# A change to a kernel

A Trainium2 kernel in raw Bass. Each change is traced through the code before it is run; then its result is given, and at the end why.

## The inputs

From the reference program:

~~~python
D_MODEL = 1024
BATCH = 1
SEQ = 256
DEPTH = 1
HEAD_DIM = 64
N_FOX_HEADS = 8
N_DSA_HEADS = 8
N_IDX_HEADS = 4
IDX_DIM = 64
TOPK_MAX = 256
Q_BLOCK = 128
N_BUCKETS = 32
MAX_DISTANCE = 128
D_FF = 4 * D_MODEL
EPS = 1e-6
FOX_W = N_FOX_HEADS * HEAD_DIM
DSA_W = N_DSA_HEADS * HEAD_DIM
SPLIT_SIZES = [
    FOX_W, FOX_W, FOX_W,
    N_FOX_HEADS,
    DSA_W, DSA_W, DSA_W,
    N_IDX_HEADS * IDX_DIM,
    IDX_DIM,
    N_IDX_HEADS,
    D_MODEL, D_MODEL,
]
D_IN = int(sum(SPLIT_SIZES))
SPLIT_POINTS = [int(v) for v in np.cumsum(SPLIT_SIZES)[:-1]]
DEPTH_2 = 2
CHUNK = 64
MEM_LEN = 256
N_A_LAYERS = DEPTH_2 // 2
N_B_LAYERS = DEPTH_2 - N_A_LAYERS
MEM_HEADS = 4
MEM_HEAD_DIM = 64
MEM_W = MEM_HEADS * MEM_HEAD_DIM
MAIN_W = D_MODEL - MEM_W
CONV_W = MAIN_W
CONV_K = 3
DIFF_HEAD_DIM = 64
DIFF_HEADS = MAIN_W // (2 * DIFF_HEAD_DIM)
DIFF_QK = DIFF_HEADS * DIFF_HEAD_DIM
ROPE_DIM = DIFF_HEAD_DIM // 4
ROPE_THETA = 500000.0
D_FF_2 = 4 * D_MODEL
SUBLN_EPS = 1e-5
def setup_inputs(seed=0):
    out = dict(first_inputs(seed))
    for name, value in second_inputs(seed + 1).items():
        if name != "x":
            out[name + "_2"] = value
    return out
def setup_inputs(seed=0):
    import zlib
    import numpy as np
    out = dict(_drawn_inputs(seed))
    spreads = {}
    factors = {'g_norm1': 3.106,
     'b_forget': 4.674,
     'g_norm2': 2.995,
     'norm_mlp_2': 4.221,
     'b_q_norm_2': 8.0,
     'b_lam_2': 3.909,
     'b_subln_2': 8.0,
     'kv_norm_2': 6.675,
     'k_norm_2': 8.0,
     'mem_norm_2': 8.0,
     'mem_q_norm_2': 8.0,
     'mem_k_norm_2': 8.0}
    for name, (base, spread) in spreads.items():
        noise = np.random.default_rng([zlib.crc32(name.encode()), seed]).standard_normal(out[name].shape)
        drawn = base * np.exp(spread * noise) if base else spread * noise
        out[name] = __import__('jax').numpy.asarray(drawn.astype(out[name].dtype))
    for name, factor in factors.items():
        out[name] = (out[name] * factor).astype(out[name].dtype)
    return out
~~~

## The kernel

This version passes the check below. Parts that the changes do not touch are left out, as marked.

~~~python
from contextlib import ExitStack
import numpy as np
import concourse.bass as bass
from concourse import mybir
F32 = mybir.dt.float32
F32R = mybir.dt.float32r
ALU = mybir.AluOpType
ACT = mybir.ActivationFunctionType
AX = mybir.AxisListType
P = 128
T = 256
TT = T // P
D = 1024
KT = D // P
HD = 64
# ... lines 16 to 33 left out
V_C, V_ADA, V_G1, V_G2, V_GF, V_MIX, V_MLP, V_KV, V_MEM = 0, 8, 56, 64, 72, 80, 96, 112, 120
V_CONV, V_SUBLN, V_BQ, V_K, V_MQ, V_MK = 128, 146, 147, 148, 149, 151
VEC_ROWS2 = 25
RING = 4
AHEAD = 3
# ... lines 39 to 44 stand in the diff
        cols = src.rearrange("(k p) n -> p k n", p=P)
        pieces = pieces or [(0, col, 256)]
        units.append(("N", name, [(at, cols[:, :, c:c + width]) for at, c, width in pieces], user))
    def k_unit(name, src, row, col, user=None):
        rows = src[row:row + 512, col:col + 512].rearrange("(k p) n -> p k n", p=P)
        units.append(("K", name, [(0, rows)], user))
    def mlp(name, up, down):
# ... lines 52 to 82 left out
    for c, user in ((MAIN_W, "a"), (2 * MAIN_W, "v"), (0, "v")):
# ... lines 84 to 98 left out
N_MEM, N_IDX, N_FOX, N_GF, N_DSA, N_GD, N_BR, N_OUT, N_MLP0 = 0, 4, 6, 12, 16, 22, 26, 30, 34
N_QM0, N_CONV, N_O0, N_MLP1, N_K, N_Q, N_V, N_O1, N_MLP2 = 66, 67, 76, 80, 112, 115, 119, 122, 126
N_UNITS = 158
# ... lines 102 to 114 left out
class Count:
    def __init__(self):
        self.n, self.turn, self.per = 0, None, 0
    def up(self, k=1):
        self.n += k
        return self.now()
    def now(self, off=0):
        v = self.n + off
        return v if self.turn is None else self.turn * self.per + v
    def enter(self, turn, per):
        self.turn, self.per, self.entered = turn, per, self.n
    def leave(self, turns):
        assert self.n - self.entered == self.per, (self.n - self.entered, self.per)
        self.n = self.entered + self.per * turns
        self.turn = None
def host_tables():
    t = np.arange(P)
    ident = np.eye(P, dtype=np.float32)
    ones = np.ones((P, P), np.float32)
# ... lines 134 to 138 left out
    half = 8
# ... lines 140 to 155 left out
    buckets = np.zeros((33, 384), np.float32)
    buckets[bucket, np.arange(384)] = dist >= 0
    buckets[32] = np.where(dist >= 0, 0, MASKED)
    return {"consts": consts, "chunks": chunks, "rope": rope, "buckets": buckets}
# ... lines 160 to 170 stand in the diff
            emptied[user] += 1
            order.append((user, emptied[user]))
        evac_value.append(emptied[user] if user else None)
    misc_no = {name: i for i, name in enumerate(MISC)}
    power_no = {name: i for i, name in enumerate(POWERS)}
    spread_no = {name: i for i, name in enumerate(SPREAD)}
# ... lines 177 to 183 left out
    with ctx:
        def sb(name, shape, dt=F32):
            return ctx.enter_context(nc.sbuf_tensor(name, shape, dt))
        def sem(name):
            return ctx.enter_context(nc.semaphore(name))
        w_raw = sb("w_raw", [P, RING, 2048])
        w_hi = sb("w_hi", [P, RING, 2048], F32R)
        w_lo = sb("w_lo", [P, RING, 2048], F32R)
        xT = sb("xT", [P, KT, T])
        h_hi = sb("h_hi", [P, KT, T], F32R)
        h_lo = sb("h_lo", [P, KT, T], F32R)
        u_hi = sb("u_hi", [P, KT, T], F32R)
        u_lo = sb("u_lo", [P, KT, T], F32R)
# ... lines 197 to 199 left out
        big = sb("big", [P, 16, T])
        head_bias = sb("head_bias", [P, HEADS, 384])
        idx = sb("idx", [P, 384])
        probs = sb("probs", [P, 2, 512])
        probsT = sb("probsT", [P, 2, 512])
        y_tok = sb("y_tok", [P, TT, 512])
        mem_k = sb("mem_k", [P, 2, 2, T])
        mem_v = sb("mem_v", [P, 2, TT, MEM_W])
        consts = sb("consts", [P, 4 * P])
        vec = sb("vec", [P, 2 * P])
        ada = sb("ada", [P, 48])
        gs = sb("gs", [P, 2, KT])
        root = sb("root", [P, root_columns])
        f_low = sb("f_low", [P, T])
        stat = sb("stat", [P, 96])
        top8 = sb("top8", [P, 2, 8])
        minus_half = sb("minus_half", [P, 1])
        rel = sb("rel", [P, 8])
# ... lines 218 to 224 stand in the diff
        qi, ki = v_tok[:, 0, :].rearrange("p (a n) -> p a n", a=2), v_tok[:, 1, 0:T]
        f_cum, rows, f_raw = y_tok[:, 0, 0:T], y_tok[:, 0, T:2 * T], y_tok[:, 1, 0:T]
        buckets, bias_row = probsT[:, 0, 0:384], probsT[:, 1, 0:384]
        toeplitz = big[:, 8:16, :]
        cosT, sinT, perm = big[:, 6, :], big[:, 7, :], big[:, 8, 0:P]
        lam_in = big[:, 9, :].rearrange("p (a d) -> p a d", a=4)
        diff_v = flat(big, 0, 6).rearrange("p (t n) -> p t n", t=TT)
        diff_q = big[:, 10:16, :]
        chunk_mask = head_bias[:, 4, :]
# ... lines 234 to 236 left out
        S_MEM, S_WI, S_MAX, S_NMAX, S_SUM, S_INV, S_DOT, S_LAM, S_NLAM = 0, 8, 16, 20, 24, 32, 36, 38, 40
        S_DMAX, S_DNMAX, S_DSUM, S_DINV, S_OSS, S_ORSTD = 44, 52, 60, 68, 76, 80
        bank = [ctx.enter_context(nc.psum_tensor(f"bank{i}", [P, 512], F32)) for i in range(8)]
        lin, acc, ps_ada, ps_misc = bank[0:2], bank[2:6], bank[6], bank[7]
# ... lines 241 to 247 stand in the diff
        hi_w, lo_w, unit_done, evac_a, evac_v = (sem(s) for s in ("hi_w", "lo_w", "unit_done", "evac_a", "evac_v"))
        fresh_ready, fresh_hi, fresh_lo = sem("fresh_ready"), sem("fresh_hi"), sem("fresh_lo")
        chain_v, chain_a, chain_g = sem("chain_v"), sem("chain_a"), sem("chain_g")
        misc_full, misc_read = sem("misc_full"), sem("misc_read")
# ... lines 252 to 257 stand in the diff
        qk_normed, rope_cos, rope_done = (sem(s) for s in ("qk_normed", "rope_cos", "rope_done"))
        f_in, f_exp, f_ln, f_ready, sel_ready, f_bc, f_copied, fox_bias = (sem(s) for s in (
            "f_in", "f_exp", "f_ln", "f_ready", "sel_ready", "f_bc", "f_copied", "fox_bias"))
        idx_mm, idx_relu, idx_added, picked, dsa_bias = (sem(s) for s in (
            "idx_mm", "idx_relu", "idx_added", "picked", "dsa_bias"))
        score_mm, score_max, exp_done, turned, turned_copied, y_turned, y_copied = (sem(s) for s in (
            "score_mm", "score_max", "exp_done", "turned", "turned_copied", "y_turned", "y_copied"))
        branch_done, half_done = sem("branch_done"), sem("half_done")
        lam_dots, lam_exp = sem("lam_dots"), sem("lam_exp")
        d_score, d_max, d_exp, mixed, d_turned, d_copied, o_copied, o_sq, o_var, o_rstd, o_scaled = (sem(s) for s in (
            "d_score", "d_max", "d_exp", "mixed", "d_turned", "d_copied", "o_copied", "o_sq", "o_var", "o_rstd", "o_scaled"))
# ... lines 269 to 291 stand in the diff
                for n in range(n0, n0 + 6):
                    load_unit(n)
                with sp.Fori(0, MLP_LOOPS) as turn:
                    for k in range(BODY):
                        n = n0 + 6 + k
                        is_up = k % 4 < 2
                        step = 2 + k // 4 if is_up else 1 + k // 4
                        at = sp.snap(turn * 1024 + (512 * step + 256 * (k % 2))) if is_up else sp.snap(turn * 2 + step)
                        free = sp.snap(turn * BODY + (n - RING + 1))
                        sp.wait_ge(lo_w, free)
                        if is_up:
                            sp.dma_start(slot_view(n, 0, 256), up_cols[:, :, bass.ds(at, 256)])\
                                .then_inc(raw_full[n % RING], 16)
                        else:
                            c0 = 512 * (k % 2)
                            sp.dma_start(w_raw[:, n % RING, :].rearrange("p (j k n) -> p j k n", j=1, k=4),
                                         down_rows[:, bass.ds(at, 1), :, c0:c0 + 512]).then_inc(raw_full[n % RING], 16)
                for n in range(n0 + 30, n0 + 32):
                    load_unit(n)
            sp.dma_start(consts[:, :], tables["consts"]).then_inc(consts_in, 16)
            sp.dma_start(mem_tok, vectors["mem"].rearrange("(t p) d -> p t d", p=P)).then_inc(mem_in, 16)
            sp.wait_ge(filled, 1)
            at = 0
            for name, count in (("c", 8), ("b_ada", 48), ("g_norm1", 8), ("g_norm2", 8), ("g_final", 8),
                                ("norm_mix", 16), ("norm_mlp", 16), ("kv_norm", 8), ("mem_norm", 8)):
                sp.dma_start(rows[at:at + count, 0:P], vectors[name].rearrange("(r p) -> r p", p=P)).then_inc(rows_in, 16)
                at += count
            sp.dma_start(rows[0:18, P:2 * P], vectors["a_conv"].rearrange("(r p) -> r p", p=P)).then_inc(rows_in, 16)
            sp.dma_start(rows[18:19, P:2 * P], vectors["b_subln"].rearrange("(r p) -> r p", p=P)).then_inc(rows_in, 16)
            at = 19
            for name, count in (("b_q_norm", 1), ("k_norm", 1), ("mem_q_norm", 2), ("mem_k_norm", 2)):
                for side in range(2):
# ... lines 324 to 357 stand in the diff
            load_mlp(N_MLP1, w["w_up"][0], w["w_down"][0])
            sp.dma_start(flat(big, 6, 9)[:, 0:2 * T + P], tables["rope"]).then_inc(late_in, 16)
            sp.dma_start(big[:, 9, :], vectors["b_lam"].partition_broadcast(P)).then_inc(late_in, 16)
            sp.dma_start(chunk_mask, tables["chunks"]).then_inc(late_in, 16)
            for n in range(N_K, N_MLP2):
                load_unit(n)
            load_mlp(N_MLP2, w["w_up"][1], w["w_down"][1])
            for tt in range(TT):
                sp.wait_ge(out_copied, 2 * tt + 2)
                sp.dma_start(out.rearrange("(t p) d -> p t d", p=P)[:, tt, :], out_tok[:, tt, :]).then_inc(y_out, 16)
            sp.wait_ge(y_out, 32)
        @block.tensor
        def _(pe):
            pairs = Count()
            def mm(dst, lhsT, rhs, start, stop):
                return pe.matmul(dst, lhsT, rhs, start=start, stop=stop, skip_group_check=True)
# ... lines 374 to 376 left out
            def start_unit(n, turn):
                pe.wait_ge(lo_w, n + 1 if turn is None else turn * BODY + (n + 1))
                if before[n]:
                    user, value = before[n]
                    pe.wait_ge(evac_a if user == "a" else evac_v, value if turn is None else turn * 4 + value)
            def product(n, hi, lo, first_tile=0, banks=None, start=True, turn=None, bank_order=False, job=None):
                start_unit(n, turn)
                banks = banks or [lin[lin_bank[n]]]
                kts, nts = (KT, 2) if units[n][0] == "N" else (4, 4)
                wh = w_hi[:, n % RING, :].rearrange("p (k n) -> p k n", k=kts)
                wl = w_lo[:, n % RING, :].rearrange("p (k n) -> p k n", k=kts)
                order = [(kt, nt) for kt in range(kts) for nt in range(nts)]
                if bank_order:
                    order = [(kt, 2 * b + i) for b in range(nts // 2) for kt in range(kts) for i in range(2)]
                for kt, nt in order:
                    if job is not None and kt % 2 == 0 and nt == 0:
                        pe.wait_ge(fresh_lo, job + kt // 2 + 1)
                    for i, (a, b) in enumerate(((wh, hi), (wh, lo), (wl, hi))):
                        last = mm(banks[nt // 2][:, (nt % 2) * T:(nt % 2) * T + T], a[:, kt, nt * P:nt * P + P],
                                  b[:, first_tile + kt, :], start and kt == 0 and nt % 2 == 0 and i == 0, kt == kts - 1 and i == 2)
                    if bank_order and kt == kts - 1 and nt == 1:
                        last.then_inc(half_done, 1)
                last.then_inc(unit_done, 1)
            def product_tok(n, hi, lo):
                start_unit(n, None)
                wh = w_hi[:, n % RING, :].rearrange("p (k n) -> p k n", k=KT)
                wl = w_lo[:, n % RING, :].rearrange("p (k n) -> p k n", k=KT)
                for kt in range(KT):
                    for tt in range(TT):
                        for i, (a, b) in enumerate(((hi, wh), (lo, wh), (hi, wl))):
                            last = mm(lin[lin_bank[n]][:, tt * T:tt * T + T], a[:, kt, tt * P:tt * P + P], b[:, kt, :],
# ... lines 408 to 420 stand in the diff
                    into_misc(f"sum{s}")
                pe.wait_ge(sq_ready, 4 * (s - 1) + q + 1)
                for i in range(2):
                    for tt in range(TT):
                        last = mm(ps_misc[:, tt:tt + 1], probs[:, q % 2, i * T + tt * P:i * T + tt * P + P], ones[:, 0:1],
                                  q == 0 and i == 0 and tt == 0, q == 3 and i == 1)
                last.then_inc(misc_full if q == 3 else sq_used, 1)
# ... lines 428 to 436 left out
            def qk_squares(name, n):
                into_misc("qk." + name)
                pe.wait_ge(evac_a, evac_value[n])
# ... lines 440 to 456 left out
            def rotate(name, src):
                into_misc("rope." + name)
                pe.wait_ge(qk_normed, qk_no["qk." + name] + 1)
                mm(ps_misc[:, :], perm, src, True, True).then_inc(misc_full, 1)
            def to_T(dst_banks, src, sem_done, wait_q=None):
# ... lines 462 to 476 left out
            def attention(name, n_pairs, q_tile, k_tile, values, blocks, span, filler):
                scores(q_tile(0), k_tile(0), span)
                for g in range(n_pairs):
# ... lines 480 to 492 left out
                    for odd in range(2):
                        pe.wait_ge(turned_copied, 2 * G + odd + 1)
                        for tt in range(TT):
                            mine = [(s, c0) for t, s, c0 in blocks if t == tt]
                            for i, (s, c0) in enumerate(mine):
                                at = (2 * odd + tt) * HD
                                last = mm(ps_misc[:, at:at + HD], probsT[:, odd, c0:c0 + P], values(2 * g + odd, s),
# ... lines 500 to 502 left out
            pe.wait_ge(rows_in, 16 * 19)
            pe.transpose(ps_misc[:, 0:P], rows[:, 0:P], ident)
            pe.transpose(ps_misc[:, P:2 * P], rows[:, P:2 * P], ident).then_inc(misc_full, 1)
# ... lines 506 to 538 stand in the diff
                if n == 5:
                    into_misc("wi")
                    pe.wait_ge(evac_a, evac_value[4])
                    for tt in range(TT):
                        last = pe.transpose(ps_misc[:, tt * P:tt * P + P], f_raw[:, tt * P:tt * P + P], ident)
                    last.then_inc(misc_full, 1)
                if n == 6:
                    pe.wait_ge(evac_a, evac_value[5])
# ... lines 547 to 553 left out
                if n == 8:
# ... lines 555 to 557 left out
                    for h in range(HEADS):
                        last = mm(acc[h // 2][:, (h % 2) * T:(h % 2) * T + T], head_bias[:, h, 0:P], f_cum, True, True)
                        if h % 2:
                            last.then_inc(f_bc, 1)
                if n == 9:
# ... lines 563 to 586 stand in the diff
            to_T(acc[0:2], y_tok, y_turned, lambda q: pe.wait_ge(branch_done, q + 1))
            pe.wait_ge(fresh_ready, J_MERGED)
            product(N_BR + 2, u_hi, u_lo, 4, acc[0:2], job=J_DSA)
            pe.wait_ge(branch_done, 4)
            product(N_BR + 3, u_hi, u_lo, 4, acc[2:4])
# ... lines 592 to 596 left out
            def mlp(n0, s, job_h, job_u):
                def up(n, turn=None, job=None):
                    product(n, h_hi, h_lo, turn=turn, job=job)
                    product(n + 1, h_hi, h_lo, turn=turn)
# ... lines 601 to 699 left out
            pe.wait_ge(evac_a, evac_value[N_V + 2])
# ... lines 701 to 730 left out
            for tt in range(TT):
                for q in range(2):
# ... lines 733 to 735 left out
                    if tt == 0 and q == 0:
                        pe.wait_ge(evac_a, emptied["a"])
# ... lines 738 to 742 left out
        def _(act):
            def link(ins):
                ins.then_inc(chain_a, 1)
                act.wait_ge(chain_a, 1)
            def split_w(n, turn=None):
# ... lines 748 to 757 stand in the diff
                if free:
                    act.wait_ge(unit_done, at(free, BODY))
                act.activation(flat(hi, tile, tile + 2), fresh[:, job % 2, :], ACT.Copy).then_inc(fresh_hi, 1)
            def evac(n, dst, func=ACT.Copy, scale=1.0):
                act.wait_ge(unit_done, n + 1)
                act.activation(dst, lin[lin_bank[n]][:, :], func, scale=scale).then_inc(evac_a, 1)
            def evac_qk(name, n, dst):
# ... lines 765 to 769 left out
                act.activation(probs[:, i % 2, :], lin[lin_bank[n]][:, :], ACT.Square).then_inc(evac_a, 1)
            def square_pair(s, q, src):
                if q >= 2:
                    act.wait_ge(sq_used, 3 * (s - 1) + q - 1)
                elif s > 1:
                    act.wait_ge(misc_full, misc_no[f"sum{s - 1}"] + 1)
                act.activation(probs[:, q % 2, :], src, ACT.Square).then_inc(sq_ready, 1)
# ... lines 777 to 792 left out
            def copy_turned(name, g, G, width):
                before_me = misc_no[f"{name}{g}"]
                for odd in range(2):
# ... lines 796 to 799 left out
                    act.activation(probsT[:, odd, 0:width], acc[2 + odd][:, 0:width], ACT.Copy).then_inc(turned_copied, 1)
# ... lines 801 to 830 left out
            act.wait_ge(misc_full, misc_no["vec"] + 1)
            act.activation(ki, lin[lin_bank[4]][:, 0:T], ACT.Copy)
            act.activation(f_raw, lin[lin_bank[4]][:, T:2 * T], ACT.Copy).then_inc(evac_a, 1)
# ... lines 834 to 837 left out
            act.activation(f_low[64:64 + HEADS, :], f_low[64:64 + HEADS, :], ACT.Ln, bias=1.0).then_inc(f_ln, 1)
# ... lines 839 to 850 left out
            for q in range(4):
                act.wait_ge(f_bc, 4)
                act.activation(head_bias[:, 2 * q:2 * q + 2, 128:384], acc[q][:, :].rearrange("p (h s) -> p h s", h=2),
                               ACT.Copy, scale=-1.0).then_inc(f_copied, 1)
            split_w(12)
            evac(9, flat(qk, 6, 8))
            for n in (10, 11):
# ... lines 858 to 860 left out
                act.activation(v_tok[:, :, c0:c0 + 256], lin[lin_bank[n]][:, :].rearrange("p (t c) -> p t c", t=TT),
                               ACT.Copy).then_inc(evac_a, 1)
# ... lines 863 to 876 left out
            for i in range(4, 6):
# ... lines 878 to 881 left out
                act.activation(v_tok[:, :, c0:c0 + 256], lin[lin_bank[n]][:, :].rearrange("p (t c) -> p t c", t=TT),
                               ACT.Copy).then_inc(evac_a, 1)
# ... lines 884 to 903 left out
            def mlp(n0, job_u, ahead=AHEAD):
                def up_step(n, step, turn=None, first=0):
# ... lines 906 to 908 left out
                    for half in range(2):
# ... lines 910 to 912 left out
                        act.wait_ge(unit_done, at(n + half + 1, BODY))
                        act.wait_ge(fresh_lo, at(job + half - 1, 4))
                        act.activation(fresh[:, half, :], lin[half][:, :], ACT.Relu).then_inc(evac_a, 1)
# ... lines 916 to 974 left out
            def evac_v_unit(i):
                act.wait_ge(unit_done, N_V + i + 1)
                act.activation(diff_v[:, :, 256 * i:256 * i + 256],
                               lin[lin_bank[N_V + i]][:, :].rearrange("p (t c) -> p t c", t=TT), ACT.Copy).then_inc(evac_a, 1)
# ... lines 979 to 997 left out
            for h in range(DIFF_HEADS):
# ... lines 999 to 1003 left out
                act.activation(probsT[:, h % 2, 0:384], ps_ada[:, 0:384], ACT.Copy).then_inc(d_copied, 1)
# ... lines 1005 to 1027 left out
        def _(pool):
# ... lines 1029 to 1032 left out
            def power(name):
                pool.wait_ge(misc_read, misc_no[name] + 1)
                at, width = root_at[name], 2 if name.startswith("sum") else 8
                pool.tensor_tensor(root[:, at:at + width], root[:, at:at + width],
                                   minus_half[:, 0:1].to_broadcast([P, width]), ALU.pow).then_inc(root_ready, 1)
            def cos_part(name, src):
                i = rope_no["rope." + name]
                pool.wait_ge(qk_normed, qk_no["qk." + name] + 1)
                if i >= 2:
                    pool.wait_ge(rope_done, i - 1)
# ... lines 1043 to 1048 stand in the diff
            pool.memset(f_cum, 0.0)
            pool.wait_ge(mem_var, 1)
            pool.tensor_tensor(stat[:, S_MEM:S_MEM + 2], stat[:, S_MEM:S_MEM + 2], minus_half[:, 0:1].to_broadcast([P, 2]),
# ... lines 1052 to 1071 stand in the diff
            pool.tensor_tensor(head_bias[:, :, 0:P], toeplitz[:, :, P:2 * P], idx[:, 0:P].unsqueeze(1).to_broadcast([P, HEADS, P]),
# ... lines 1073 to 1078 stand in the diff
                split_h(J_MERGED + q, h_lo, h_hi, 2 * q)
            def norm(s, job=None):
                power(f"sum{s}")
                if job is not None:
                    for q in range(4):
                        split_h(job + q, h_lo, h_hi, 2 * q)
# ... lines 1085 to 1129 left out
        def _(dve):
            chain = Count()
            def link(ins):
                ins.then_inc(chain_v, 1)
                dve.wait_ge(chain_v, chain.up())
            def split_w(n, turn=None):
# ... lines 1136 to 1143 stand in the diff
                from_misc(name)
                width, count = (2, D) if name.startswith("sum") else (8, HD)
                dve.tensor_scalar(root[:, root_at[name]:root_at[name] + width], ps_misc[:, 0:width], 1.0 / count, eps,
                                  ALU.mult, ALU.add).then_inc(misc_read, 1)
# ... lines 1148 to 1172 left out
            def rope_add(name, dst):
# ... lines 1174 to 1180 left out
                dve.tensor_tensor(dst, rope_sin, rope_cosines[:, i % 2, :], ALU.add).then_inc(rope_done, 1)
# ... lines 1182 to 1214 left out
            dve.tensor_copy(vec[:, :], ps_misc[:, 0:2 * P]).then_inc(misc_read, 1)
# ... lines 1216 to 1218 left out
            dve.tensor_scalar(vec[:, V_MQ:V_MQ + 2], vec[:, V_MQ:V_MQ + 2], HD ** -0.5, None, ALU.mult).then_inc(vec_ready, 1)
# ... lines 1220 to 1226 left out
            dve.wait_ge(vec_ready, 1)
            for q in range(4):
                dst = fresh_slot(J_MEM + q)
                dve.wait_ge(mem_turned, q + 1)
                for i in range(2):
                    k = 2 * q + i
# ... lines 1233 to 1245 stand in the diff
                                          op0=ALU.add, op1=ALU.mult))
            dve.wait_ge(spread_full, spread_no["sum1"] + 1)
            normed(J_H1, gs[:, 0, :], acc[0], ada[:, 0:8])
            rstd_read()
# ... lines 1250 to 1255 left out
            dve.wait_ge(evac_a, evac_value[4])
# ... lines 1257 to 1268 left out
            dve.tensor_tensor_scan(f_cum[64:64 + HEADS, :], ones[64:64 + HEADS, 0:1].to_broadcast([HEADS, T]), z, 0.0,
                                   ALU.mult, ALU.add).then_inc(f_ready, 1)
# ... lines 1271 to 1302 left out
            from_misc("row")
            dve.tensor_copy(bias_row[0:HEADS, :], ps_misc[0:HEADS, 0:384]).then_inc(misc_read, 1)
            split_w(13)
            pick_eight()
            split_w(14)
            pick_eight()
            dve.wait_ge(ada_done, 24)
            link(dve.tensor_tensor(ada[:, 16:48], ps_ada[:, 16:48], vec[:, V_ADA + 16:V_ADA + 48], ALU.add))
            dve.scalar_tensor_tensor(out=gs[:, 1, :], in0=ada[:, 32:40], scalar=1.0, in1=vec[:, V_G2:V_G2 + 8],
                                     op0=ALU.add, op1=ALU.mult)
            dve.wait_ge(fox_bias, 1)
            def sigmoid(n, tile):
                dve.wait_ge(evac_a, evac_value[n])
                gate = flat(big, tile, tile + 2)
                dve.tensor_scalar(gate, gate, 0.5, 0.5, ALU.mult, ALU.add)
            for g in range(4):
                maxima(G_FOX + g, CAUSAL_SPAN, G_FOX)
                split_w(N_GF + g + AHEAD)
# ... lines 1321 to 1337 left out
            for half in range(2):
                split_w(N_BR + half + AHEAD)
                dve.wait_ge(unit_done, N_BR + half + 1)
# ... lines 1341 to 1345 left out
            for half in range(2):
                split_w(N_BR + 2 + half + AHEAD)
                dve.wait_ge(unit_done, N_BR + 2 + half + 1)
                for q in (2 * half, 2 * half + 1):
                    gate = flat(big, 8 + 2 * q, 8 + 2 * q + 2)
                    link(dve.tensor_tensor(gate, gate, acc[q][:, :], ALU.mult))
                    dve.tensor_tensor(fresh_slot(J_MERGED + q), gate, flat(big, 2 * q, 2 * q + 2), ALU.add)\
                        .then_inc(fresh_ready, 1)
            for i in range(4):
                n = N_OUT + i
                split_w(n + AHEAD)
                dve.wait_ge(unit_done, n + 1)
                for j in range(2):
                    k = 2 * i + j
                    last = dve.scalar_tensor_tensor(out=xT[:, k, :], in0=lin[lin_bank[n]][:, j * T:j * T + T],
                                                    scalar=ada[:, 16 + k:17 + k], in1=xT[:, k, :], op0=ALU.mult, op1=ALU.add)
# ... lines 1362 to 1370 left out
            def mlp(n0, job_u, gate=None, ahead=AHEAD):
                def up_step(n, step, turn=None):
                    at = lambda value, per: value if turn is None else turn * per + value
                    for half in range(2):
                        split_w(n + half + ahead, turn)
                        dve.wait_ge(evac_a, at(evac_value[n + half], 4))
# ... lines 1377 to 1389 left out
                for q in range(4):
                    if q % 2 == 0:
                        dve.wait_ge(half_done, halves.up())
                    else:
                        dve.wait_ge(unit_done, n0 + 30 + q // 2 + 1)
                    if gate is None:
                        pair = flat(xT, 2 * q, 2 * q + 2)
                        dve.tensor_tensor(pair, acc[q][:, :], pair, ALU.add).then_inc(xt_ready, 1)
# ... lines 1398 to 1424 left out
            def conv(i):
                n = N_CONV + 3 + i
                dve.wait_ge(unit_done, n + 1)
                dve.wait_ge(evac_a, evac_value[N_CONV + i])
                c = flat(big, 2 * i, 2 * i + 2)
                dve.tensor_tensor(c, c, lin[lin_bank[n]][:, :], ALU.mult).then_inc(evac_v, 1)
                dve.wait_ge(evac_v, evac_value[n])
# ... lines 1432 to 1449 left out
            for i in range(3):
# ... lines 1451 to 1454 left out
                dve.tensor_tensor(dst, flat(big, 6 + 2 * i, 8 + 2 * i), lin[lin_bank[n]][:, :], ALU.mult).then_inc(evac_v, 1)
                dve.drain().then_inc(fresh_ready, 1)
            def residual(n0, splits=4):
                for i in range(4):
# ... lines 1459 to 1463 left out
                    dve.tensor_tensor(pair, lin[lin_bank[n]][:, :], pair, ALU.add).then_inc(evac_v, 1)
# ... lines 1465 to 1556 left out
            def o_mean(h):
                dve.wait_ge(o_sq, h + 1)
                at = 2 * (h % 2)
                dve.tensor_scalar(stat[:, S_ORSTD + at:S_ORSTD + at + 2], stat[:, S_OSS + at:S_OSS + at + 2], 1.0 / (2 * HD),
                                  SUBLN_EPS, ALU.mult, ALU.add).then_inc(o_var, 1)
# ... lines 1562 to 1625 left out
~~~

## The check

Each version is built for the chip and then run in the instruction-level simulator with its race detector on. The run must end, and the outputs must be finite and agree with the reference within bounds. A version can fail by a data race, a semaphore race, a deadlock, NaN or inf, wrong values, a read of memory that it has not written, or a refusal by the build. The simulator fills memory that was never written with NaN and refuses most reads of bytes that still belong to an earlier tile.

## Change 1, to the kernel above

~~~diff
--- before.py
+++ after.py
@@ -39,6 +39,19 @@
 FF_STEPS = FF // 512
 MLP_LOOPS = 3
 BODY = 8
+ADA_UNITS = 24
+ADA_FIRST = 8
+ADA_VECTOR = (0, 2, 4, 6)
+def plan_loads():
+    order = [("w", 0), ("a", 0), ("w", 1), ("a", 1), ("a", 2), ("w", 2), ("a", 3), ("a", 4), ("w", 3), ("a", 5), ("a", 6),
+             ("a", 7), ("w", 4)]
+    a = ADA_FIRST
+    for n in range(5, N_UNITS):
+        order.append(("w", n))
+        if a < ADA_UNITS and n % 5 != 4:
+            order.append(("a", a))
+            a += 1
+    return order
 def plan_units(w):
     units = []
     def n_unit(name, src, col, user, pieces=None):
@@ -160,11 +173,15 @@
 def two_blocks(nc, x, w, vectors, tables, out):
     units = plan_units(w)
     assert len(units) == N_UNITS
-    raw_value, lin_bank, before, evac_value = [], [], [], []
-    slot_count, emptied, order = [0] * RING, {"a": 0, "v": 0}, []
-    for n, (_, _, pieces, user) in enumerate(units):
-        slot_count[n % RING] += 16 * len(pieces)
-        raw_value.append(slot_count[n % RING])
+    loads = plan_loads()
+    slot_of, value_of, slot_count = {}, {}, [0] * RING
+    for i, (kind, n) in enumerate(loads):
+        slot_count[i % RING] += 16 * (len(units[n][2]) if kind == "w" else 1)
+        slot_of[kind, n], value_of[kind, n] = i % RING, slot_count[i % RING]
+    assert all(slot_of["w", n] == n % RING for n in range(N_MLP0, N_UNITS))
+    lin_bank, before, evac_value = [], [], []
+    emptied, order = {"a": 0, "v": 0}, []
+    for n, (_, _, _, user) in enumerate(units):
         lin_bank.append(len(order) % 2 if user else None)
         before.append(order[-2] if user and len(order) >= 2 else None)
         if user:
@@ -218,7 +235,8 @@
         def flat(t, a, b):
             return t[:, a:b, :].rearrange("p a n -> p (a n)")
         ident, ones, heads2, causal = (consts[:, i * P:i * P + P] for i in range(4))
-        ada_ring = [big[:, 8 * s:8 * s + 8, :] for s in range(2)]
+        u_spare = [u_hi[:, k, :].bitcast(F32) for k in range(4, 8)] + [u_lo[:, k, :].bitcast(F32) for k in range(4, 8)]
+        ada_part = [big[:, a, :] for a in range(ADA_FIRST)] + [u_spare[a % 8] for a in range(ADA_FIRST, ADA_UNITS)]
         mem_tok = flat(qk, 0, 8).rearrange("p (t n) -> p t n", t=TT)
         x_tok = flat(head_bias, 0, HEADS)[:, 0:TT * D].rearrange("p (t n) -> p t n", t=TT)
         out_tok = x_tok
@@ -241,7 +259,6 @@
         SKEW = 384 + 1
         bias_dram = nc.dram_tensor("bias_rows", (HEADS, P * SKEW), F32, kind="Internal").ap()
         raw_full = [sem(f"raw_full{s}") for s in range(RING)]
-        ada_full = [sem(f"ada_full{s}") for s in range(2)]
         consts_in, rows_in, mem_in, x_in, small_in = (sem(s) for s in (
             "consts_in", "rows_in", "mem_in", "x_in", "small_in"))
         bias_out, bias_in, late_in, y_out = (sem(s) for s in ("bias_out", "bias_in", "late_in", "y_out"))
@@ -252,6 +269,7 @@
         filled, vec_ready = sem("filled"), sem("vec_ready")
         mem_sq, mem_var, mem_rstd, mem_scaled, mem_turned = (sem(s) for s in (
             "mem_sq", "mem_var", "mem_rstd", "mem_scaled", "mem_turned"))
+        ada_mul_v, ada_mul_g = sem("ada_mul_v"), sem("ada_mul_g")
         ada_done, ada_ready, x_turned = sem("ada_done"), sem("ada_ready"), sem("x_turned")
         xt_ready, sq_ready, sq_used, root_ready, spread_full, spread_read = (sem(s) for s in (
             "xt_ready", "sq_ready", "sq_used", "root_ready", "spread_full", "spread_read"))
@@ -269,23 +287,53 @@
         out_turned, out_copied = sem("out_turned"), sem("out_copied")
         CAUSAL_BLOCKS, CAUSAL_SPAN = [(0, 0, 0), (1, 0, 128), (1, 1, 256)], [(0, 128), (128, 384)]
         FULL_BLOCKS, FULL_SPAN = [(0, 0, 0), (0, 1, 128), (1, 0, 256), (1, 1, 384)], [(0, 256), (256, 512)]
+        def ada_multiply(engine, a, chain, step):
+            slot = slot_of["a", a]
+            tiles = w_raw[:, slot, :].rearrange("p (k n) -> p k n", k=KT)
+            engine.wait_ge(raw_full[slot], value_of["a", a])
+            if a >= ADA_FIRST + 8:
+                engine.wait_ge(ada_done, a - 7)
+            part = ada_part[a]
+            engine.tensor_scalar(part, tiles[:, 0, :], vec[:, V_C:V_C + 1], None, ALU.mult).then_inc(chain, 1)
+            for k in range(1, KT):
+                engine.wait_ge(chain, step())
+                last = engine.scalar_tensor_tensor(out=part, in0=tiles[:, k, :], scalar=vec[:, V_C + k:V_C + k + 1], in1=part,
+                                                   op0=ALU.mult, op1=ALU.add)
+                if k < KT - 1:
+                    last.then_inc(chain, 1)
+            return last
         block = ctx.enter_context(nc.Block())
         @block.sync
         def _(sp):
             def slot_view(n, at, width):
+                slot = w_raw[:, slot_of["w", n], :]
                 if units[n][0] == "N":
-                    return w_raw[:, n % RING, :].rearrange("p (k n) -> p k n", k=KT)[:, :, at:at + width]
-                return w_raw[:, n % RING, :].rearrange("p (k n) -> p k n", k=4)
+                    return slot.rearrange("p (k n) -> p k n", k=KT)[:, :, at:at + width]
+                return slot.rearrange("p (k n) -> p k n", k=4)
+            position = {what: i for i, what in enumerate(loads)}
+            def slot_free(kind, n):
+                i = position[kind, n] - RING
+                if i < 0:
+                    return
+                kind, m = loads[i]
+                if kind == "w":
+                    sp.wait_ge(lo_w, m + 1)
+                elif m in ADA_VECTOR:
+                    sp.wait_ge(ada_mul_v, ADA_VECTOR.index(m) + 1)
+                else:
+                    sp.wait_ge(ada_mul_g, m + 1 - sum(v < m for v in ADA_VECTOR))
             def load_unit(n):
-                if n >= RING:
-                    sp.wait_ge(lo_w, n - RING + 1)
+                slot_free("w", n)
                 for at, src in units[n][2]:
-                    sp.dma_start(slot_view(n, at, src.shape[-1]), src).then_inc(raw_full[n % RING], 16)
+                    sp.dma_start(slot_view(n, at, src.shape[-1]), src).then_inc(raw_full[slot_of["w", n]], 16)
             def load_ada(a):
-                if a >= 2:
-                    sp.wait_ge(ada_done, a - 1)
+                slot_free("a", a)
+                s = slot_of["a", a]
                 cols = w["w_ada"].rearrange("(k p) n -> p k n", p=P)[:, :, 256 * a:256 * a + 256]
-                sp.dma_start(ada_ring[a % 2], cols).then_inc(ada_full[a % 2], 16)
+                sp.dma_start(w_raw[:, s, :].rearrange("p (k n) -> p k n", k=KT), cols).then_inc(raw_full[s], 16)
+            def load(first, last):
+                for kind, n in loads[position[first]:position[last] + 1]:
+                    (load_unit if kind == "w" else load_ada)(n)
             def load_mlp(n0, up, down):
                 up_cols = up.rearrange("(k p) n -> p k n", p=P)
                 down_rows = down.rearrange("(j k p) n -> p j k n", j=FF_STEPS, p=P)
@@ -324,34 +372,21 @@
                     sp.dma_start(rows[at:at + count, P + HD * side:P + HD * side + HD],
                                  vectors[name].rearrange("(r p) -> r p", p=HD)).then_inc(rows_in, 16)
                 at += count
-            load_ada(0)
-            load_ada(1)
-            load_unit(0)
+            load(("w", 0), ("w", 1))
             sp.dma_start(x_tok, x.rearrange("(t p) d -> p t d", p=P)).then_inc(x_in, 16)
-            load_unit(1)
+            load(("a", 1), ("w", 2))
             sp.dma_start(rel[0:32, :], vectors["rel_bias"].rearrange("(b h) -> b h", h=HEADS)).then_inc(small_in, 16)
             sp.dma_start(rel[64:64 + HEADS, 0:1], vectors["b_forget"].rearrange("(h o) -> h o", o=1)).then_inc(small_in, 16)
             sp.dma_start(buckets[0:33, :], tables["buckets"]).then_inc(small_in, 16)
-            for a in (2, 4, 6):
-                load_ada(a)
-                load_ada(a + 1)
-                if a < 6:
-                    load_unit(1 + a // 2)
-            for n in range(4, 8):
-                load_unit(n)
-            for k in range(8):
-                load_ada(8 + 2 * k)
-                load_ada(9 + 2 * k)
-                load_unit(8 + k)
+            load(("a", 3), ("w", 15))
             sp.wait_ge(misc_read, misc_no["row"] + 1)
             sp.dma_start(bass.AP(bias_dram.tensor, bias_dram.offset, [[P * SKEW, HEADS], [SKEW, P], [1, 384]]),
                          bias_row[0:HEADS, :].unsqueeze(1).to_broadcast([HEADS, P, 384])).then_inc(bias_out, 16)
             sp.wait_ge(bias_out, 16)
-            sp.wait_ge(ada_done, 24)
+            sp.wait_ge(ada_ready, 1)
             sp.dma_start(toeplitz, bass.AP(bias_dram.tensor, bias_dram.offset + P - 1, [[SKEW - 1, P], [P * SKEW, HEADS], [1, T]]))\
                 .then_inc(bias_in, 16)
-            for n in range(16, N_MLP0):
-                load_unit(n)
+            load(loads[position["w", 15] + 1], ("w", N_MLP0 - 1))
             load_mlp(N_MLP0, w["w_mlp1"], w["w_mlp2"])
             for n in range(N_QM0, N_MLP1):
                 load_unit(n)
@@ -408,13 +443,14 @@
                                       kt == 0 and tt == 0 and i == 0, kt == KT - 1 and i == 2)
                 last.then_inc(unit_done, 1)
             def ada_unit(a):
-                pe.wait_ge(ada_full[a % 2], 16 * (a // 2 + 1))
-                if a == 8:
+                if a in ADA_VECTOR:
+                    pe.wait_ge(ada_mul_v, ADA_VECTOR.index(a) + 1)
+                else:
+                    pe.wait_ge(ada_mul_g, a + 1 - sum(v < a for v in ADA_VECTOR))
+                if a == ADA_FIRST:
                     pe.wait_ge(ada_ready, 1)
                 for nt in range(2):
-                    for kt in range(KT):
-                        last = mm(ps_ada[:, 2 * a + nt:2 * a + nt + 1], ada_ring[a % 2][:, kt, nt * P:nt * P + P],
-                                  vec[:, V_C + kt:V_C + kt + 1], kt == 0, kt == KT - 1)
+                    last = mm(ps_ada[:, 2 * a + nt:2 * a + nt + 1], ada_part[a][:, nt * P:nt * P + P], ones[:, 0:1], True, True)
                 last.then_inc(ada_done, 1)
             def add_squares(s, q):
                 if q == 0:
@@ -506,33 +542,30 @@
             pe.wait_ge(mem_scaled, 2)
             to_T(acc, mem_tok, mem_turned)
             pe.wait_ge(vec_ready, 1)
-            ada_unit(0)
-            ada_unit(1)
             product(0, u_hi, u_lo, job=J_MEM)
-            ada_unit(2)
-            ada_unit(3)
             product_tok(1, u_hi, u_lo)
             qk_squares("mem0", 0)
             pe.wait_ge(x_in, 16)
             to_T(acc, x_tok, x_turned, lambda q: pe.wait_ge(fresh_ready, q + 1))
-            for a in (4, 5):
+            product(2, u_hi, u_lo)
+            for q in range(4):
+                add_squares(1, q)
+            for a in range(3):
                 ada_unit(a)
-                add_squares(1, 2 * a - 8)
-                add_squares(1, 2 * a - 7)
-            product(2, u_hi, u_lo)
-            ada_unit(6)
-            ada_unit(7)
+            product_tok(3, u_hi, u_lo)
             spread_sum(1, acc[0])
-            product_tok(3, u_hi, u_lo)
+            for a in range(3, ADA_FIRST):
+                ada_unit(a)
             qk_squares("mem1", 2)
-            for k in range(8):
-                n = N_IDX + k
-                ada_unit(8 + 2 * k)
-                ada_unit(9 + 2 * k)
+            ada_at = {loads[i - 1 if loads[i - 1][0] == "w" else i][1]: n for i, (kind, n) in enumerate(loads)
+                      if kind == "a" and n >= ADA_FIRST}
+            for n in range(N_IDX, N_GF):
                 if n < 10:
                     product(n, h_hi, h_lo, job=J_H1 if n == N_IDX else None)
                 else:
                     product_tok(n, h_hi, h_lo)
+                if n in ada_at:
+                    ada_unit(ada_at[n])
                 if n == 4:
                     spread_qk("mem0", acc[1])
                     spread_qk("mem1", acc[2])
@@ -563,24 +596,25 @@
                     into_misc("row")
                     pe.wait_ge(small_in, 48)
                     mm(ps_misc[0:HEADS, 0:384], rel[0:33, :], buckets[0:33, :], True, True).then_inc(misc_full, 1)
+            def with_ada(n, multiply):
+                multiply(n, h_hi, h_lo)
+                if n in ada_at:
+                    ada_unit(ada_at[n])
             pe.wait_ge(f_copied, 4)
             pe.wait_ge(evac_a, evac_value[11])
             attention("fox", 4, lambda g: qk[:, g, :], lambda g: qk[:, 4 + g, :],
                       lambda h, s: v_tok[:, s, h * HD:h * HD + HD], CAUSAL_BLOCKS, CAUSAL_SPAN,
-                      lambda g: product(N_GF + g, h_hi, h_lo))
-            product(N_DSA, h_hi, h_lo)
+                      lambda g: with_ada(N_GF + g, product))
+            with_ada(N_DSA, product)
             pe.wait_ge(misc_read, misc_no["fox3"] + 1)
             to_T(acc[0:2], y_tok, y_turned)
             for n in range(N_DSA + 1, N_GD):
-                if n < N_DSA + 4:
-                    product(n, h_hi, h_lo)
-                else:
-                    product_tok(n, h_hi, h_lo)
+                with_ada(n, product if n < N_DSA + 4 else product_tok)
             pe.wait_ge(fresh_ready, J_DSA)
             pe.wait_ge(evac_a, evac_value[N_GD - 1])
             attention("dsa", 4, lambda g: qk[:, g, :], lambda g: qk[:, 4 + g, :],
                       lambda h, s: v_tok[:, s, h * HD:h * HD + HD], CAUSAL_BLOCKS, CAUSAL_SPAN,
-                      lambda g: product(N_GD + g, h_hi, h_lo))
+                      lambda g: with_ada(N_GD + g, product))
             product(N_BR, u_hi, u_lo, 0, acc[0:2], job=J_FOX)
             product(N_BR + 1, u_hi, u_lo, 0, acc[2:4])
             pe.wait_ge(misc_read, misc_no["dsa3"] + 1)
@@ -748,10 +782,11 @@
                 if n >= N_UNITS:
                     return
                 at = lambda value, per: value if turn is None else turn * per + value
-                act.wait_ge(raw_full[n % RING], at(raw_value[n], 32))
+                slot = slot_of["w", n]
+                act.wait_ge(raw_full[slot], at(value_of["w", n], 32))
                 if n >= RING:
                     act.wait_ge(unit_done, at(n - RING + 1, BODY))
-                act.activation(w_hi[:, n % RING, :], w_raw[:, n % RING, :], ACT.Copy).then_inc(hi_w, 1)
+                act.activation(w_hi[:, n % RING, :], w_raw[:, slot, :], ACT.Copy).then_inc(hi_w, 1)
             def split_h(job, hi, tile, turn=None, free=None):
                 at = lambda value, per: value if turn is None else turn * per + value
                 act.wait_ge(fresh_ready, at(job + 1, 4))
@@ -1043,6 +1078,9 @@
                 for a in range(2):
                     last = pool.tensor_tensor(rope_cosines[:, i % 2, a * T:a * T + T], src[:, a * T:a * T + T], cosT, ALU.mult)
                 last.then_inc(rope_cos, 1)
+            added = Count()
+            def ada_unit(a):
+                ada_multiply(pool, a, chain_g, added.up).then_inc(ada_mul_g, 1)
             pool.memset(minus_half[:, :], -0.5)
             pool.memset(rel[:, :], 1.0)
             pool.memset(rows, 0.0).then_inc(filled, 1)
@@ -1052,20 +1090,30 @@
                                ALU.pow).then_inc(mem_rstd, 1)
             for q in range(4):
                 split_h(J_MEM + q, u_lo, u_hi, 2 * q)
+            pool.wait_ge(vec_ready, 1)
+            ada_unit(1)
+            ada_unit(3)
             power("qk.mem0")
+            ada_unit(5)
             pool.wait_ge(x_turned, 4)
             pool.tensor_copy(head_bias[:, :, 0:P], ident[:, 64:64 + HEADS].unsqueeze(2).to_broadcast([P, HEADS, P]))\
                 .then_inc(sel_ready, 1)
             power("sum1")
+            ada_unit(7)
             for q in range(4):
                 split_h(J_H1 + q, h_lo, h_hi, 2 * q)
             power("qk.mem1")
+            for a in range(ADA_FIRST, 14):
+                ada_unit(a)
             pool.wait_ge(f_copied, 4)
             mask = causal.unsqueeze(1).to_broadcast([P, HEADS, P])
             pool.tensor_tensor(head_bias[:, :, 0:P], head_bias[:, :, P:2 * P], mask, ALU.add)
             pool.tensor_tensor(head_bias[:, :, 2 * P:3 * P], head_bias[:, :, 2 * P:3 * P], mask, ALU.add).then_inc(fox_bias, 1)
+            for a in range(14, 19):
+                ada_unit(a)
             for q in range(2):
                 split_h(J_FOX + q, u_lo, u_hi, 2 * q)
+            ada_unit(19)
             pool.wait_ge(bias_in, 16)
             pool.wait_ge(picked, 1)
             pool.wait_ge(score_max, HEADS)
@@ -1073,6 +1121,8 @@
                                ALU.add)
             pool.tensor_tensor(head_bias[:, :, P:3 * P], toeplitz, idx[:, P:3 * P].unsqueeze(1).to_broadcast([P, HEADS, 2 * P]),
                                ALU.add).then_inc(dsa_bias, 1)
+            for a in range(20, ADA_UNITS):
+                ada_unit(a)
             for q in range(2):
                 split_h(J_DSA + q, u_lo, u_hi, 4 + 2 * q)
             for q in range(4):
@@ -1136,8 +1186,10 @@
                 if n >= N_UNITS:
                     return
                 dve.wait_ge(hi_w, n + 1 if turn is None else turn * BODY + (n + 1))
-                dve.tensor_tensor(w_lo[:, n % RING, :], w_raw[:, n % RING, :], w_hi[:, n % RING, :].bitcast(F32),
+                dve.tensor_tensor(w_lo[:, n % RING, :], w_raw[:, slot_of["w", n], :], w_hi[:, n % RING, :].bitcast(F32),
                                   ALU.subtract).then_inc(lo_w, 1)
+            def ada_unit(a):
+                ada_multiply(dve, a, chain_v, chain.up).then_inc(ada_mul_v, 1)
             def from_misc(name):
                 dve.wait_ge(misc_full, misc_no[name] + 1)
             def mean_square(name, eps=EPS):
@@ -1233,13 +1285,16 @@
                     last = dve.tensor_scalar(dst[:, i * T:i * T + T], acc[q][:, i * T:i * T + T], vec[:, V_MEM + k:V_MEM + k + 1],
                                              None, ALU.mult)
                 last.then_inc(fresh_ready, 1)
-            for n in range(AHEAD + 1):
+            for n in range(3):
                 split_w(n)
+                ada_unit(ADA_VECTOR[n])
             mean_square("qk.mem0")
+            split_w(3)
+            ada_unit(ADA_VECTOR[3])
             mean_square("sum1")
             split_w(4)
             split_w(5)
-            dve.wait_ge(ada_done, 8)
+            dve.wait_ge(ada_done, ADA_FIRST)
             dve.tensor_tensor(ada[:, 0:16], ps_ada[:, 0:16], vec[:, V_ADA:V_ADA + 16], ALU.add).then_inc(ada_ready, 1)
             dve.wait_ge(ada_ready, 1)
             link(dve.scalar_tensor_tensor(out=gs[:, 0, :], in0=ada[:, 8:16], scalar=1.0, in1=vec[:, V_G1:V_G1 + 8],
~~~

### Trace

1. The hunks, in the diff's order.
 - `plan_loads` builds one load order of weight units and ada units.
 - `slot_of`, `value_of`: `w_raw` slots and `raw_full` values now follow load position; `raw_value` goes.
 - `ada_ring` goes. `ada_part` is `big` tiles 0 to 7, then `u_hi`/`u_lo` tiles 4 to 7 seen as F32.
 - `ada_full` goes; `ada_mul_v` and `ada_mul_g` come.
 - `ada_multiply` runs on DVE or Pool, chained on `chain_v` or `chain_g`.
 - SP: `slot_free`, `load_ada` into `w_raw`, `load`; toeplitz now waits `ada_ready`, not `ada_done` 24.
 - PE: `ada_unit` is two one-column matmuls against `ones`; its place moves, through `ada_at` and `with_ada`, as far as N_GD.
 - ACT and DVE `split_w` index `slot_of`.
 - Pool: ada units 1, 3, 5, 7, then 8 to 23 spread out.
 - DVE: ada units 0, 2, 4, 6 among splits 0 to 3.

2. Load positions. The first 13 entries are w0 a0 w1 a1 a2 w2 a3 a4 w3 a5 a6 a7 w4, in slots 0 1 2 3 0 1 2 3 0 1 2 3 0. After them: w5 13, a8 14, w6 15, a9 16, w7 17, a10 18, w8 19, a11 20, w9 21, w10 22, a12 23, w11 24, a13 25, w12 26, a14 27, w13 28, a15 29, w14 30, w15 31. Ada units continue: a16 after w15, a17 w16, a18 w17, a19 w18, none after w19, a20 w20, a21 w21, a22 w22, a23 w23. From w24 the position is n+24, so w30 is 54 and its slot 2 equals 30 % 4. The assert holds.

3. Slot reuse. Does a refill overrun a reader? w2 at position 5 replaces a0 and waits `ada_mul_v` 1. a4 at 7 replaces a1 and waits `ada_mul_g` 1 (1+1-1). a5 at 9 replaces w2 and waits `lo_w` 3; DVE's subtraction itself waits `hi_w`, so ACT's read is covered too. w15 at 31 replaces a14 and waits `ada_mul_g` 14+1-4 = 11, and a14 is Pool's eleventh (1, 3, 5, 7, 8 to 14). Each refill waits for the whole previous use, so two loads in flight never share a `raw_full`. Closed by `slot_free`.

4. Multiply chain. At k=1 the wait takes the next `chain` value, which the `tensor_scalar` raised. At k=7 the wait covers k=6, and the last instruction increments only the mul semaphore. Seven increments meet seven waits. On DVE the same `chain` Count serves `link`, so values stay in step. Any other uses of `chain_g` on Pool would lie in left-out lines. Is the seed vector ready? Pool has `pool.wait_ge(vec_ready, 1)` and DVE an earlier `dve.wait_ge(vec_ready, 1)`. The operands are SBUF on both engines, so Pool touches no PSUM.

5. Does a8 on Pool overwrite `u_hi` tile 4 while unit 3 still reads it? Pool runs `power("qk.mem1")` first, which waits `misc_read` for `qk.mem1`. DVE gives that after PE's `qk_squares("mem1", 2)`, issued behind `product_tok(3...)`. The Trainium skill's page "TensorE: Matmul & The Clock Gate" says MATMULs complete in program order, so unit 3 has been read. For a16, the wait `ada_done` 9 covers a8's read. Closed.

6. PSUM. Each ada column is one matmul with start True. Clearing the bank's bits removes no data (the Trainium skill, "PSUM — Partial Sum Buffer"), and nothing accumulates there, so earlier columns stand. DVE's read of `ps_ada[:, 0:16]` waits `ada_done` 8, and PE waits `ada_ready` before a8. The bank is never shared at that point.

7. Early progress of all queues. DVE goes split 0, a0, split 1, a2, split 2, a4, `qk.mem0`, split 3, a6, `sum1`. Split 2 needs w2, which needs a0. a4 needs a1 from Pool, which waits `vec_ready`. PE's `product_tok(3...)` needs `lo_w` 4, which DVE gives after `qk.mem0`; PE issued those squares earlier. a6 needs a3 from Pool, before `power("qk.mem0")`. a5 needs split 2. a7 needs a4. No cycle closes here. `ada_done` reaches 8 after Pool's a7, behind `power("sum1")`, whose squares PE has already issued.

8. Where does `ada_done` have to reach 24? The second reader of `ps_ada` is untouched by any hunk. On DVE, in order: `split_w(13)`, `pick_eight()`, `split_w(14)`, `pick_eight()`, `dve.wait_ge(ada_done, 24)`. Before the change all 24 units were issued on PE by n = 11, in the loop `for k in range(8)` with `ada_unit(9 + 2 * k)`, so this wait could be met. Where are they now?

9. `ada_at` by hand: a at position i follows a w at i-1, so the key is that w: 5→8, 6→9, 7→10, 8→11, 10→12, 11→13, 12→14, 13→15, 15→16, and so on to 23→23. The loop `range(N_IDX, N_GF)` covers n = 4 to 11, so it issues a8 to a13. The fox fillers are units 12 to 15, N_DSA runs 16 to 21, and the dsa fillers start at 22. Hence a23 comes on PE only after product 23.

10. What does product 23, or even 15, need? `start_unit` has `pe.wait_ge(lo_w, n + 1)`: unit 15 waits `lo_w` 16. At DVE's wait, splits 0 to 14 are issued, so `lo_w` is at most 15. Could split 15 be issued sooner, in a left-out line? The next printed split is `split_w(N_GF + g + AHEAD)`, which at g = 0 is 12+0+3 = 15. It stands after the wait, in the same DVE program. A double split of 15 would shift every `lo_w` value, so split 15 is this one.

11. The count at the standstill. PE gets at most through unit 14 and a15, so `ada_done` is at most 16. Before that, the fox attention also needs DVE's `maxima(G_FOX + g, ...)`, which likewise stands after the wait, so fewer units may be reached. DVE waits for 24, PE for DVE. Pool cannot help: it only fills parts, and `ada_done` is incremented by PE alone in `last.then_inc(ada_done, 1)`. SP cannot help either, since loads raise no `ada_done`. The cycle closes on every schedule.

12. Remaining places, briefly. Toeplitz is loaded into `big` tiles 8 to 15, which no ada part uses, and `ada_ready` suffices for tiles 0 to 7 not to matter. `big` tiles 0 to 7 are read by a0 to a7 before PE's indexer products, ahead of the later gate writes. The ring in the MLP loops has n ≥ 36 with slot n % 4 and 32 per turn. None of these fails ahead of the standstill.

13. Weighing. The data paths of the early part hold: slot reuse, chain, spare `u` tiles and the `ps_ada` bank each close. The one certain fault is the kept `dve.wait_ge(ada_done, 24)`, now placed before the splits that PE needs to issue ada units 16 to 23. The smaller doubt is Pool's `scalar_tensor_tensor` at build time and any unseen uses of `chain_g`; neither is shown to fail. The forecast is a deadlock around the start of the fox attention.

Verdict before the run: it deadlocks (chance of passing: 3 in 100).

### Result

The version was refused by the build.

~~~text
ValueError: I-8323: Engine Pool is invalid for TensorScalarPtr instruction. Must be DVE. A scalar_tensor_tensor runs only on the Vector engine (DVE), and the compiler refuses the program. Use nc.vector.scalar_tensor_tensor
  line 1062, in two_blocks: @block.gpsimd
  line 1094, in _: ada_unit(1)
  line 1083, in ada_unit: ada_multiply(pool, a, chain_g, added.up).then_inc(ada_mul_g, 1)
  line 300, in ada_multiply: last = engine.scalar_tensor_tensor(out=part, in0=tiles[:, k, :], scalar=vec[:, V_C + k:V_C + k + 1], in1=part,
~~~

## Trying a fix

The build refuses `scalar_tensor_tensor` on Pool. `ada_multiply` serves both engines, and its loop calls `engine.scalar_tensor_tensor`; `ada_unit(1)` is Pool's first call, so the build stops at k = 1. Pool needs `tensor_tensor`, which it already uses. One product of all eight tiles, in place in the `w_raw` slot, followed by seven adds needs no new space and keeps seven increments for seven waits. A semaphore of Pool's own keeps `added` independent of any other use of `chain_g`. The refusal hides the standstill of steps 8 to 11: DVE waits for `ada_done` 24 before the split that unit 15 needs. That wait and its two readers belong before the N_OUT loop, the first printed use of `ada` columns from 16 up.

~~~diff
--- before.py
+++ after.py
@@ -270,5 +270,5 @@
         mem_sq, mem_var, mem_rstd, mem_scaled, mem_turned = (sem(s) for s in (
             "mem_sq", "mem_var", "mem_rstd", "mem_scaled", "mem_turned"))
-        ada_mul_v, ada_mul_g = sem("ada_mul_v"), sem("ada_mul_g")
+        ada_mul_v, ada_mul_g, ada_add_g = sem("ada_mul_v"), sem("ada_mul_g"), sem("ada_add_g")
         ada_done, ada_ready, x_turned = sem("ada_done"), sem("ada_ready"), sem("x_turned")
         xt_ready, sq_ready, sq_used, root_ready, spread_full, spread_read = (sem(s) for s in (
@@ -295,9 +295,9 @@
                 engine.wait_ge(ada_done, a - 7)
             part = ada_part[a]
-            engine.tensor_scalar(part, tiles[:, 0, :], vec[:, V_C:V_C + 1], None, ALU.mult).then_inc(chain, 1)
+            engine.tensor_tensor(tiles, tiles, vec[:, V_C:V_C + KT].unsqueeze(2).to_broadcast([P, KT, T]),
+                                 ALU.mult).then_inc(chain, 1)
             for k in range(1, KT):
                 engine.wait_ge(chain, step())
-                last = engine.scalar_tensor_tensor(out=part, in0=tiles[:, k, :], scalar=vec[:, V_C + k:V_C + k + 1], in1=part,
-                                                   op0=ALU.mult, op1=ALU.add)
+                last = engine.tensor_tensor(part, tiles[:, 0, :] if k == 1 else part, tiles[:, k, :], ALU.add)
                 if k < KT - 1:
                     last.then_inc(chain, 1)
@@ -1081,5 +1081,5 @@
             added = Count()
             def ada_unit(a):
-                ada_multiply(pool, a, chain_g, added.up).then_inc(ada_mul_g, 1)
+                ada_multiply(pool, a, ada_add_g, added.up).then_inc(ada_mul_g, 1)
             pool.memset(minus_half[:, :], -0.5)
             pool.memset(rel[:, :], 1.0)
@@ -1362,8 +1362,4 @@
             split_w(14)
             pick_eight()
-            dve.wait_ge(ada_done, 24)
-            link(dve.tensor_tensor(ada[:, 16:48], ps_ada[:, 16:48], vec[:, V_ADA + 16:V_ADA + 48], ALU.add))
-            dve.scalar_tensor_tensor(out=gs[:, 1, :], in0=ada[:, 32:40], scalar=1.0, in1=vec[:, V_G2:V_G2 + 8],
-                                     op0=ALU.add, op1=ALU.mult)
             dve.wait_ge(fox_bias, 1)
             def sigmoid(n, tile):
@@ -1407,4 +1403,8 @@
                     dve.tensor_tensor(fresh_slot(J_MERGED + q), gate, flat(big, 2 * q, 2 * q + 2), ALU.add)\
                         .then_inc(fresh_ready, 1)
+            dve.wait_ge(ada_done, ADA_UNITS)
+            link(dve.tensor_tensor(ada[:, 16:48], ps_ada[:, 16:48], vec[:, V_ADA + 16:V_ADA + 48], ALU.add))
+            dve.scalar_tensor_tensor(out=gs[:, 1, :], in0=ada[:, 32:40], scalar=1.0, in1=vec[:, V_G2:V_G2 + 8],
+                                     op0=ALU.add, op1=ALU.mult)
             for i in range(4):
                 n = N_OUT + i
~~~

Pool now runs only `tensor_tensor` in `ada_multiply`, and a refill of the slot still waits for the unit's last add. Before the N_OUT loop DVE has already waited for the branch units, which PE issues after ada unit 23, so the moved wait adds no cycle. The remaining risk lies in left-out order: ACT's early splits against the `J_MEM` jobs, and `picked` against splits 23 and 24, whose loads now depend on Pool. F32 writes into `u_hi` may also be refused. Chance of passing: 57 in 100.

The patched version was refused by the build.

~~~text
DOES NOT COMPILE: [INTERNAL_ERROR] [NCC_INLA001] Unhandled exception with message: === BIR verification failed ===
Reason: Instruction output is consumed by FP32r matmult I-582 but is not rounded to FP32r
Instruction: I-8403
Opcode: TensorTensor
Instruction Source: (TensorTensor: I-8403)Source Kernel "kernel:"File "kernel.py",line 301
Output index: 0
Argument AP:
Access Pattern: [[2048,128],[1,256]]
Offset: 1024
Memory Location: {u_hi}@SB<0,139392>(128x8192)#Internal DebugInfo: <u_hi||[128, 8, 256]>
[cut]
~~~

### A second try, on top of the first

The first fault is gone: `tensor_tensor` passes on Pool, and a refusal that it hid now shows. Whether the standstill is cured is not yet tested. The message, cut at its end, names a `TensorTensor` at line 301 writing `u_hi` at offset 1024. Tiles have 256 elements, so this is tile 4, the first of `u_spare`. The change's `.bitcast(F32)` makes the add write plain F32 into a tensor that FP32r matmuls also consume; the `u_lo` half has the same slip. Writes there must be rounded to F32R. To keep precision, the sum is gathered in F32 in tile 0 of the slot, rounded into `u_hi`, and its remainder goes into `u_lo`. PE adds both against `ones`. Two tiles per unit leave four places, so unit a waits for `ada_done` a - 3.

~~~diff
--- before.py
+++ after.py
@@ -236,6 +236,6 @@
             return t[:, a:b, :].rearrange("p a n -> p (a n)")
         ident, ones, heads2, causal = (consts[:, i * P:i * P + P] for i in range(4))
-        u_spare = [u_hi[:, k, :].bitcast(F32) for k in range(4, 8)] + [u_lo[:, k, :].bitcast(F32) for k in range(4, 8)]
-        ada_part = [big[:, a, :] for a in range(ADA_FIRST)] + [u_spare[a % 8] for a in range(ADA_FIRST, ADA_UNITS)]
+        ada_part = [[big[:, a, :]] for a in range(ADA_FIRST)]
+        ada_part += [[u_hi[:, 4 + a % 4, :], u_lo[:, 4 + a % 4, :]] for a in range(ADA_FIRST, ADA_UNITS)]
         mem_tok = flat(qk, 0, 8).rearrange("p (t n) -> p t n", t=TT)
         x_tok = flat(head_bias, 0, HEADS)[:, 0:TT * D].rearrange("p (t n) -> p t n", t=TT)
@@ -292,14 +292,20 @@
             tiles = w_raw[:, slot, :].rearrange("p (k n) -> p k n", k=KT)
             engine.wait_ge(raw_full[slot], value_of["a", a])
-            if a >= ADA_FIRST + 8:
-                engine.wait_ge(ada_done, a - 7)
-            part = ada_part[a]
+            if a >= ADA_FIRST + 4:
+                engine.wait_ge(ada_done, a - 3)
+            total, end = tiles[:, 0, :], tiles[:, KT - 1, :]
             engine.tensor_tensor(tiles, tiles, vec[:, V_C:V_C + KT].unsqueeze(2).to_broadcast([P, KT, T]),
                                  ALU.mult).then_inc(chain, 1)
-            for k in range(1, KT):
+            for k in range(1, KT - 1):
                 engine.wait_ge(chain, step())
-                last = engine.tensor_tensor(part, tiles[:, 0, :] if k == 1 else part, tiles[:, k, :], ALU.add)
-                if k < KT - 1:
-                    last.then_inc(chain, 1)
+                engine.tensor_tensor(total, total, tiles[:, k, :], ALU.add).then_inc(chain, 1)
+            engine.wait_ge(chain, step())
+            last = engine.tensor_tensor(ada_part[a][0], total, end, ALU.add)
+            if a >= ADA_FIRST:
+                last.then_inc(chain, 1)
+                engine.wait_ge(chain, step())
+                engine.tensor_tensor(total, total, ada_part[a][0].bitcast(F32), ALU.subtract).then_inc(chain, 1)
+                engine.wait_ge(chain, step())
+                last = engine.tensor_tensor(ada_part[a][1], total, end, ALU.add)
             return last
         block = ctx.enter_context(nc.Block())
@@ -451,5 +457,8 @@
                     pe.wait_ge(ada_ready, 1)
                 for nt in range(2):
-                    last = mm(ps_ada[:, 2 * a + nt:2 * a + nt + 1], ada_part[a][:, nt * P:nt * P + P], ones[:, 0:1], True, True)
+                    for i, part in enumerate(ada_part[a]):
+                        part = part if a < ADA_FIRST else part.bitcast(F32)
+                        last = mm(ps_ada[:, 2 * a + nt:2 * a + nt + 1], part[:, nt * P:nt * P + P], ones[:, 0:1],
+                                  i == 0, i == len(ada_part[a]) - 1)
                 last.then_inc(ada_done, 1)
             def add_squares(s, q):
~~~

Every write into `u_hi` and `u_lo` now has their own F32R type, so the verifier's objection falls away. Seven waits still meet seven increments, nine meet nine for units from 8 on. The shorter rotation holds: a18, for instance, waits for a14, which PE issues after unit 12 without needing a18. The waits of left-out lines, such as `picked` and ACT's first splits, remain the main doubt; an unseen use of `u` tiles is a smaller one. Chance of passing: 60 in 100.

The patched version passed the check.

The run confirms the patched version as a whole; it was not run on a chip. It cures both refusals and moves the `ada_done` wait, a hunk not tested alone. It gives up DVE's fused `scalar_tensor_tensor` and the eight-tile rotation of the spare `u` tiles, now four pairs. `ada_add_g` guards against unseen uses of `chain_g`; no run shows that it was needed. The doubts about left-out waits did not come true.

## Why change 1 failed

Two build rules decide the case, both from the messages. A `scalar_tensor_tensor` runs only on DVE, wherever its operands lie; before the change the printed Pool arithmetic was `tensor_tensor`, and each printed `scalar_tensor_tensor` stood on `dve`.

The second rule showed once the first refusal was gone: as the message puts it for a `TensorTensor`, an output consumed by an FP32r matmul must be rounded to FP32r by the instruction that writes it. A `.bitcast(F32)` on the destination removes that rounding, even where PE reads the ada data itself as F32. Before the change the ada data lay in `big`, an F32 tensor, so `u_hi` and `u_lo` were not its destination.

The standstill of steps 8 to 11 is a third fault by the printed lines, but no run reached it.

On a chip. The build refuses this version, so no program exists and nothing reaches a chip.

The trace in hindsight. Step 4 missed the first refusal. It closed with "The operands are SBUF on both engines, so Pool touches no PSUM", which tests the memory and never the instruction against the engine. Step 5 tested the spare `u` tiles for overlap and order, not for the type of the write, so its "Closed" holds for the order alone; step 13 took it for the spare tiles as a whole. Step 13 then named "Pool's `scalar_tensor_tensor` at build time" as "the smaller doubt", though a build refusal precedes any wait, so the forecast of a deadlock named the wrong result.

Printed signs were there: Pool's older printed compute is `tensor_tensor`, `tensor_copy` and `memset`, and `u_hi` and `u_lo` are declared `F32R` while `u_spare` takes `.bitcast(F32)`. They only raise the question; the messages answer it.

Steps 8 to 11 hold by the printed lines. In the patched version the wait is `dve.wait_ge(ada_done, ADA_UNITS)`, just before the `N_OUT` loop.

Step 12 also gives n ≥ 36 for the MLP loops; with `n = n0 + 6 + k` and `N_MLP0` = 34 the first is 40.

To carry over. When a change hands an instruction to another engine, above all through a helper that takes `engine` as an argument, check each instruction kind against each engine passed in, apart from where its operands lie, and rank a build refusal above any runtime fault. When a change borrows a tensor that FP32r matmuls consume, check the type of each write into it as well as the order.
